# A change to a kernel

A Trainium2 kernel in Tile. Each change is traced through the code before it is run; then its result is given, and at the end why.

## The inputs

From the reference program:

~~~python
D_MODEL = 1024
BATCH = 1
SEQ = 1024
DEPTH = 2
GRID_W = 64
CTX_LEN = 256
N_MOD = 6
EPS = 1e-6
ROPE_THETA = 10000.0
BLOCK = 128
CONV_DIM = 512
MLA_HEADS = 8
MLA_Q_LORA = 256
MLA_KV_LORA = 128
MLA_NOPE = 64
MLA_ROPE = 32
MLA_V = 64
SWA_HEADS = 16
SWA_KV_HEADS = 4
SWA_HEAD_DIM = 64
WINDOW = 128
N_EXPERTS = 16
EC_CAPACITY = 2
D_FF_EXPERT = 1024
AB_SPLITS = [CONV_DIM, 2 * CONV_DIM, 3 * CONV_DIM, 3 * CONV_DIM + MLA_Q_LORA, 3 * CONV_DIM + MLA_Q_LORA + MLA_KV_LORA]
AB_IN = 3 * CONV_DIM + MLA_Q_LORA + MLA_KV_LORA + MLA_ROPE
AB_OUT = CONV_DIM + MLA_HEADS * MLA_V
SWA_QKV = (SWA_HEADS + 2 * SWA_KV_HEADS) * SWA_HEAD_DIM
N_EVEN = (DEPTH + 1) // 2
N_ODD = DEPTH // 2
kernel_name = "hybrid_dit_conv_mla_swa_ecmoe"
_drawn_inputs = setup_inputs
def setup_inputs(seed: int = 0) -> dict:
    key = jax.random.key(seed)
    ks = jax.random.split(key, 32)
    nrm = jax.random.normal
    D, F, E = D_MODEL, D_FF_EXPERT, N_EXPERTS
    f32 = jnp.float32
    return {
        "x": nrm(ks[0], (BATCH, SEQ, D), f32),
        "c": nrm(ks[1], (BATCH, D), f32),
        "ctx": nrm(ks[2], (BATCH, CTX_LEN, D), f32),
        "c_ctx": nrm(ks[3], (D,), f32),
        "mod_w": nrm(ks[4], (DEPTH, D, N_MOD * D), f32) * (0.5 * D ** -0.5),
        "mod_b": nrm(ks[5], (DEPTH, N_MOD * D), f32) * 0.01,
        "norm1_g": 1.0 + 0.01 * nrm(ks[6], (DEPTH, D), f32),
        "norm2_g": 1.0 + 0.01 * nrm(ks[7], (DEPTH, D), f32),
        "ab_w_in": nrm(ks[8], (N_EVEN, D, AB_IN), f32) * D ** -0.5,
        "conv_w": nrm(ks[9], (N_EVEN, 3, CONV_DIM), f32) * 3 ** -0.5,
        "conv_b": nrm(ks[10], (N_EVEN, CONV_DIM), f32) * 0.01,
        "mla_q_norm_g": 1.0 + 0.01 * nrm(ks[11], (N_EVEN, MLA_Q_LORA), f32),
        "mla_w_uq": nrm(ks[12], (N_EVEN, MLA_Q_LORA, MLA_HEADS * (MLA_NOPE + MLA_ROPE)), f32) * MLA_Q_LORA ** -0.5,
        "mla_kv_norm_g": 1.0 + 0.01 * nrm(ks[13], (N_EVEN, MLA_KV_LORA), f32),
        "mla_w_ukv": nrm(ks[14], (N_EVEN, MLA_KV_LORA, MLA_HEADS * (MLA_NOPE + MLA_V)), f32) * MLA_KV_LORA ** -0.5,
        "ab_w_out": nrm(ks[15], (N_EVEN, AB_OUT, D), f32) * AB_OUT ** -0.5,
        "swa_w_qkv": nrm(ks[16], (N_ODD, D, SWA_QKV), f32) * D ** -0.5,
        "swa_sink": nrm(ks[17], (N_ODD, SWA_HEADS), f32) * 0.5,
        "swa_w_out": nrm(ks[18], (N_ODD, SWA_HEADS * SWA_HEAD_DIM, D), f32) * (SWA_HEADS * SWA_HEAD_DIM) ** -0.5,
        "router_w": nrm(ks[19], (DEPTH, D, E), f32) * D ** -0.5,
        "exp_w_gate": nrm(ks[20], (DEPTH, E, D, F), f32) * D ** -0.5,
        "exp_w_up": nrm(ks[21], (DEPTH, E, D, F), f32) * D ** -0.5,
        "exp_w_down": nrm(ks[22], (DEPTH, E, F, D), f32) * F ** -0.5,
        "final_g": 1.0 + 0.01 * nrm(ks[23], (D,), f32),
    }
def setup_inputs(seed=0):
    import zlib
    import numpy as np
    out = dict(_drawn_inputs(seed))
    spreads = {}
    factors = {'ctx': 8.452,
     'mod_b': 4.027,
     'norm1_g': 22.716,
     'norm2_g': 64.0,
     'conv_b': 200.0,
     'mla_q_norm_g': 200.0,
     'mla_w_uq': 10.469,
     'mla_kv_norm_g': 200.0,
     'swa_sink': 8.0,
     'final_g': 200.0,
     'c_ctx': 3.152,
     'mla_w_ukv': 3.641,
     'swa_w_qkv': 2.741,
     'swa_w_out': 2.749}
    for name, (base, spread) in spreads.items():
        noise = np.random.default_rng([zlib.crc32(name.encode()), seed]).standard_normal(out[name].shape)
        drawn = base * np.exp(spread * noise) if base else spread * noise
        out[name] = __import__('jax').numpy.asarray(drawn.astype(out[name].dtype))
    for name, factor in factors.items():
        out[name] = (out[name] * factor).astype(out[name].dtype)
    return out
~~~

## The kernel

This version passes the check below. Parts that the changes do not touch are left out, as marked.

~~~python
import numpy as np
from contextlib import ExitStack, contextmanager
import concourse.bass as bass
from concourse import mybir
from concourse._compat import with_exitstack
from concourse.masks import make_identity
F32 = mybir.dt.float32
QUEUES = {mybir.EngineType.PE, mybir.EngineType.Activation, mybir.EngineType.DVE, mybir.EngineType.Pool, mybir.EngineType.SP}
F32R = mybir.dt.float32r
BF16 = mybir.dt.bfloat16
I32 = mybir.dt.int32
U32 = mybir.dt.uint32
AF = mybir.ActivationFunctionType
ALU = mybir.AluOpType
AX = mybir.AxisListType
# ... lines 16 to 20 left out
NT = NX + NC
TC = NC // 128
TX = NX // 128
TT = NT // 128
E = 16
# ... lines 26 to 34 left out
MLA_ORDER = [
    ("sum0", 1), ("T18", 2), ("S0a", 0), ("ob", 3), ("S0b", 0), ("eM1", 1), ("fin", 3), ("M", 0),
# ... lines 37 to 56 left out
def hybrid_block_kernel(ctx, tc, A, out, dbg=None, upto=99):
# ... lines 58 to 60 left out
    def sbuf(name, side=None):
        return tc.tile_pool(name=name, bufs=1, side=side, reuse_waits="tile")
    const = ctx.enter_context(sbuf("const"))
    dram = ctx.enter_context(tc.tile_pool(name="dram", bufs=1, space=DRAM))
    cur = {}
    @contextmanager
    def psum(name, **tags):
        with tc.tile_pool(name=name, bufs=1, space=PSUM, reuse_waits="tile") as p:
            old = dict(cur)
            cur.clear()
            cur.update(p=p, tags=tags)
            yield
            cur.clear()
            cur.update(old)
    def bank(tag, name):
        bufs, banks = cur["tags"][tag]
# ... lines 77 to 82 stand in the diff
    act.copy(identb, ident)
    rp = ctx.enter_context(sbuf("route"))
    router = {}
    modr = dram.tile([2, 2, 6 * D], F32, name="modr")
    yTd = dram.tile([8, 128, NT], F32, name="yTd")
# ... lines 88 to 97 left out
    def hilo(hi, lo, src):
        act.copy(hi, src)
# ... lines 100 to 134 left out
    def columns(c, rows, scratch, tag):
        n = len(rows) * 8
        for i, r in enumerate(rows):
            sp.dma_start(scratch[i * 8:i * 8 + 8, :], r.rearrange("(k p) -> k p", p=128))
        p = bank(tag, "pcol")
        pe.transpose(p[:, :n], scratch[:n, :], ident[:n, :n])
        act.copy(c, p[:, :n].rearrange("p (r k) -> p r k", k=8))
    class Ring:
        def __init__(self, raws):
            self.raws, self.turn = list(raws), 0
        def more(self, raws):
            self.raws, self.turn = list(raws) + self.raws[self.turn:] + self.raws[:self.turn], 0
        def less(self, pool_):
            self.raws = [r for r in self.raws[self.turn:] + self.raws[:self.turn] if r[0] is not pool_]
            self.turn = 0
        def tile(self, shape, dtype=F32):
            p, bufs = self.raws[self.turn]
            self.turn = (self.turn + 1) % len(self.raws)
            return p.tile(shape, dtype, tag="raw", bufs=bufs, name="raw")
    class Ahead:
        def __init__(self):
            self.st = ExitStack()
            self.pool = self.st.enter_context(sbuf("pre0"))
# ... lines 158 to 162 left out
        def load(self):
            self.raw = [self.read(ring.tile([128, 2, D]), c) for c in range(3)]
            self.first = [ring.tile([128, 2, D], F32R) for _ in range(2)]
# ... lines 166 to 174 left out
    def modulation(cs, l, part, pool_):
        pm = bank("C", "pm")
        for k in range(8):
# ... lines 178 to 182 left out
            w = ring.tile([128, 2048])
# ... lines 184 to 195 left out
    def steps(gen, n):
        for _ in range(n):
            next(gen, None)
    def transposes8(src, n=8):
        outs = []
        for b in range(0, n, 4):
            p = bank("B", "ptr")
# ... lines 203 to 206 left out
    def layer0_conv(hp, wp, cp):
        hT = [[hp.tile([128, 8, 256], F32R, name=f"hT{g}_{i}") for i in range(2)] for g in range(5)]
        csil = hp.tile([128, 16], F32, name="csil")
# ... lines 210 to 213 left out
        cs = hp.tile([128, 8, 2, 16], F32, name="cs")
        dve.tensor_copy(cs, csil.rearrange("p (k s) -> p k s", s=2).unsqueeze(3).to_broadcast([128, 8, 2, 16]))
        cols = hp.tile([128, 2, 2, 8], F32, name="cols0")
        ngc = hp.tile([128, 8], F32, name="ngc")
        class Group:
            def __init__(self, g):
                self.g, self.s, self.p = g, 1 if g == 0 else 0, {}
            def load(self):
                self.x = ring.tile([128, 2, D])
                sp.dma_start(self.x, A["xin"][self.g * 256:(self.g + 1) * 256, :].rearrange("(t p) n -> p t n", p=128))
            def norm(self):
                ss = cp.tile([128, 2], F32, tag="ssx", bufs=2, name="ssx")
                for i in range(2):
                    junk = cp.tile([128, D], F32, tag="junk", bufs=1, name="junk")
                    act.activation(junk, self.x[:, i], AF.Square, accum_out=ss[:, i:i + 1])
                r = rstd(cp, ss, 2, D, "rx")
                self.dg = cp.tile([128, 2, 128], F32, tag="dg", bufs=2, name="dg")
                for i in range(2):
                    dve.tensor_scalar(self.dg[:, i], ident, r[:, i:i + 1], None, op0=ALU.mult)
            def T(self, b, tag="B"):
                p = self.p[b] = bank(tag, "pxn")
                for k in range(2):
                    for i in range(2):
                        f = slice((b * 2 + k) * 128, (b * 2 + k + 1) * 128)
                        pe.matmul(p[:, k * 256 + i * 128:k * 256 + i * 128 + 128], self.x[:, i, f], self.dg[:, i],
                                  start=True, stop=True)
            def parts(self, b):
                for i in range(2):
                    k = b * 2 + i
                    p = self.p[b][:, i * 256:(i + 1) * 256]
                    hi, lo = hT[self.g][0][:, k], hT[self.g][1][:, k]
                    sc, sh = cols[:, self.s, 1, k:k + 1], cols[:, self.s, 0, k:k + 1]
                    act.activation(hi, p, AF.Identity, scale=sc, bias=sh)
                    h = cp.tile([128, 256], F32, tag="h", bufs=2, name="h")
                    dve.tensor_scalar(h, p, sc, sh, op0=ALU.mult, op1=ALU.add)
                    (pool if i else dve).tensor_sub(lo, h, hi.bitcast(F32))
        class Chunk:
            def __init__(self, c0, n):
                self.c0, self.n, self.raw, self.wh, self.wl = c0, n, [], [], []
            def load(self, i):
                raw = ring.tile([128, 4, self.n])
# ... lines 255 to 263 left out
        groups = [Group(g) for g in range(5)]
        first = modulation(cs, 0, 0, wp)
        groups[0].load()
        steps(first, 1)
        groups[0].norm()
        steps(first, 2)
        chunks[0].load(0)
        groups[0].T(0, "A")
        groups[0].T(1, "A")
        steps(first, 2)
        chunks[0].parts()
        chunks[0].parts()
        groups[0].T(2, "A")
        groups[0].T(3, "A")
        steps(first, 3)
        chunks[0].load(1)
        groups[1].load()
        pc = bank("B", "pcol")
        pe.transpose(pc[:, :8], ngr, ident[:8, :8])
        act.copy(ngc, pc[:, :8])
# ... lines 284 to 287 left out
        pc = bank("B", "pcol")
# ... lines 289 to 298 left out
        groups[0].parts(0)
        groups[0].parts(1)
        chunks[0].parts()
        chunks[0].parts()
        groups[0].parts(2)
        groups[0].parts(3)
        groups[1].norm()
        cw = cp.tile([128, 4, 4], F32, name="cw")
        sp.dma_start(cw, A["convp"])
        for g in range(2, 5):
            groups[g].load()
        rest = modulations(cs, [(0, 1), (0, 2), (1, 0), (1, 1), (1, 2)], wp)
        turn = [0]
        for j in range(4):
# ... lines 313 to 315 left out
            y = cp.tile([128, NT], F32, tag="y", bufs=1, name="y")
            for c in (0, NC + 1, NC + 2, NT + 3):
                dve.memset(z[:, c:c + 1], 0.0)
            def proj(f, g):
                p = bank("A", "pc")[:, :256]
# ... lines 321 to 329 stand in the diff
                yy = y[:, yo:yo + n]
                dve.tensor_scalar(yy, z[:, zo - 1:zo - 1 + n], cw[:, j, 0:1], None, op0=ALU.mult)
                dve.scalar_tensor_tensor(yy, z[:, zo:zo + n], cw[:, j, 1:2], yy, op0=ALU.mult, op1=ALU.add)
                dve.scalar_tensor_tensor(yy, z[:, zo + 1:zo + 1 + n], cw[:, j, 2:3], yy, op0=ALU.mult, op1=ALU.add)
            def gate(g, p):
                sl = slice(g * 256, (g + 1) * 256)
                dve.scalar_tensor_tensor(y[:, sl], y[:, sl], cw[:, j, 3:4], p, op0=ALU.add, op1=ALU.mult)
            for g in range(5):
                sl = slice(g * 256, (g + 1) * 256)
                nxt = groups[g + 1] if j == 0 and g < 4 else None
                z0 = 1 if g == 0 else 3 + g * 256
                def ahead(bs):
                    if nxt:
                        for b in bs:
# ... lines 344 to 360 stand in the diff
                    chunks[j + 1].load(1)
                    chunks[j + 1].parts()
                    chunks[j + 1].parts()
            taps(NC + 3, NC, NX)
            for g in range(1, 4):
# ... lines 366 to 374 left out
        return hT, chunks[4], rest
    def latents(lp, hT, w, rest, kvT, kT, latT):
        glat = lp.tile([128, 384], F32, name="glat")
        load_bcast(glat[:, :256], A["mla_q_norm_g"], 0, 256)
        load_bcast(glat[:, 256:], A["mla_kv_norm_g"], 0, 128)
        rc, rsn = [lp.tile([128, TX, 32], F32, name=n) for n in ("rc", "rsn")]
        for i, t in enumerate((rc, rsn)):
            sp.dma_start(t, A["rope32"][i].rearrange("(t p) c -> p t c", p=128))
        class Latent:
            def __init__(self, g):
                self.g = g
                self.ss = lp.tile([128, 4], F32, tag="ssl", bufs=2, name="ssl")
                self.p, self.q, self.lat = {}, {}, {}
            def M(self, i):
                p = self.p[i] = bank("A", "pl")[:, :416]
                for k in range(8):
                    mm3(p, hT[self.g][0][:, k, i * 128:i * 128 + 128], hT[self.g][1][:, k, i * 128:i * 128 + 128],
                        w.wh[k], w.wl[k], k == 0, k == 7)
            def sq(self, i):
                junk = lp.tile([128, 256], F32, tag="junk", bufs=1, name="junkl")
                act.activation(junk, self.p[i][:, :256], AF.Square, accum_out=self.ss[:, 2 * i:2 * i + 1])
                act.activation(junk[:, :128], self.p[i][:, 256:384], AF.Square, accum_out=self.ss[:, 2 * i + 1:2 * i + 2],
                               scale=float(np.sqrt(2.0)))
            def norm(self):
                r = rstd(lp, self.ss, 4, 256, "rl")
                for i in range(2):
                    t, p = self.g * 2 + i, self.p[i]
                    lat = self.lat[i] = lp.tile([128, 416], F32, tag="lat", bufs=4, name="lat")
                    kr = lat[:, 384:416]
                    if t < TC:
                        act.copy(kr, p[:, 384:416])
                    else:
                        t2 = lp.tile([128, 2, 32], F32, tag="krt", bufs=2, name="krt")
                        kv_ = p[:, 384:416].rearrange("p (a b q) -> p a b q", a=2, b=2)
                        sv = rsn[:, t - TC, :].rearrange("p (a b q) -> p a b q", a=2, b=2)
                        tv = t2[:, 1, :].rearrange("p (a b q) -> p a b q", a=2, b=2)
                        dve.tensor_tensor(t2[:, 0, :], p[:, 384:416], rc[:, t - TC, :], op=ALU.mult)
                        dve.tensor_tensor(tv[:, :, 0, :], kv_[:, :, 1, :], sv[:, :, 0, :], op=ALU.mult)
                        dve.tensor_tensor(tv[:, :, 1, :], kv_[:, :, 0, :], sv[:, :, 1, :], op=ALU.mult)
                        dve.tensor_add(kr, t2[:, 0, :], t2[:, 1, :])
                    dve.scalar_tensor_tensor(lat[:, :256], p[:, :256], r[:, 2 * i:2 * i + 1], glat[:, :256], op0=ALU.mult, op1=ALU.mult)
                    dve.scalar_tensor_tensor(lat[:, 256:384], p[:, 256:384], r[:, 2 * i + 1:2 * i + 2], glat[:, 256:],
                                             op0=ALU.mult, op1=ALU.mult)
            def T(self, i):
                q, lat = bank("B", "plt"), self.lat[i]
                for b in range(3):
                    pe.transpose(q[:, b * 128:(b + 1) * 128], lat[:, b * 128:(b + 1) * 128], ident)
                pe.transpose(q[:96, 384:512], lat[:, 320:416], ident)
                t = self.g * 2 + i
                ts = slice(t * 128, (t + 1) * 128)
                hilo(latT[0][:, :, ts], latT[1][:, :, ts], q[:, :256].rearrange("p (k t) -> p k t", t=128))
# ... lines 426 to 454 stand in the diff
                ring.less(rx)
            r_ = rs.enter_context(sbuf("l0r", side="right"))
            kvT = [r_.tile([128, NT], F32R, name=f"kvT{i}") for i in range(2)]
# ... lines 458 to 465 stand in the diff
        with sbuf("l0a") as ap_, sbuf("l0t") as tp:
            V = [ap_.tile([128, 8, 2, 64], F32R, name=f"V{t}") for t in range(TT)]
            wk = [ap_.tile([128, 512], F32R, name=f"wk{i}") for i in range(2)]
            kT.append([ap_.tile([96, NT], F32R, name=f"kT1_{i}") for i in range(2)])
            qT = {}
            class Head:
                def K(self, h, j, tag="O"):
                    kh, kl = kT[h % 2]
# ... lines 474 to 477 left out
                    if j in (0, 2, 4):
# ... lines 479 to 481 left out
                        mm3(o, wk[0][:, h * 64:(h + 1) * 64], wk[1][:, h * 64:(h + 1) * 64],
                            kvT[0][:, c0:c0 + n], kvT[1][:, c0:c0 + n], True, True)
                        self.ops.append((kh[:64, c0:c0 + n], kl[:64, c0:c0 + n], o))
                    if j in (1, 3, 4):
                        t0 = {1: 0, 3: 4, 4: 8}[j]
                        n = min(4, TT - t0)
# ... lines 488 to 491 left out
                        self.ops.append((qT[h][0][:, ts], qT[h][1][:, ts], p[:96, o0:o0 + n * 128]))
                def Khi(self):
                    for hi, lo, src in self.ops:
                        act.copy(hi, src)
                def Klo(self):
# ... lines 497 to 507 stand in the diff
                for i, t in enumerate((rc, rsn)):
                    sp.dma_start(t, A["rope32"][i].rearrange("(t p) c -> p t c", p=128))
                for i in range(2):
                    pool.tensor_copy(kT[1][i][64:96, :], kT[0][i][64:96, :].bitcast(F32))
                qtok = []
                for i in range(5):
                    q2 = ring.tile([128, 2, 8, 96])
                    qtok += [q2[:, 0], q2[:, 1]]
                sc = float(np.float32(96.0) ** np.float32(-0.5))
                def values(t):
                    ts = slice(t * 128, (t + 1) * 128)
                    p = bank("A", "pv")
                    mm3(p, kvT[0][:, ts], kvT[1][:, ts], wv[0], wv[1], True, True)
                    pv = p.rearrange("p (h d) -> p h d", d=64)
                    hilo(V[t][:, :, 0, :], V[t][:, :, 1, :], pv)
                def queries(t):
                    ts = slice(t * 128, (t + 1) * 128)
                    qt = qtok[t]
                    for c in range(2):
                        p = bank("A", "pq")[:, :384]
                        for k in range(2):
                            mm3(p, latT[0][:, k, ts], latT[1][:, k, ts],
                                wq[0][:, k, c * 384:(c + 1) * 384], wq[1][:, k, c * 384:(c + 1) * 384], k == 0, k == 1)
                        act.activation(qt[:, c * 4:(c + 1) * 4, :], p.rearrange("p (h d) -> p h d", d=96), AF.Copy, scale=sc)
                    if t >= TC:
                        t1 = qp.tile([128, 8, 32], F32, tag="t1", bufs=2, name="t1")
                        t2 = qp.tile([128, 8, 32], F32, tag="t2", bufs=2, name="t2")
# ... lines 535 to 538 left out
                        dve.tensor_tensor(t1, rot, rc[:, t - TC, :].unsqueeze(1).to_broadcast([128, 8, 32]), op=ALU.mult)
                        for b in range(2):
                            dve.tensor_tensor(t5[:, :, :, b, :], r5[:, :, :, 1 - b, :],
                                              s4[:, :, b, :].unsqueeze(1).to_broadcast([128, 8, 2, 8]), op=ALU.mult)
                        dve.tensor_add(rot, t1, t2)
                def head0(j):
# ... lines 545 to 558 stand in the diff
                head0(4)
            if "q0" in dbg:
                for t in range(TT):
                    pool.dma_start(dbg["q0"][t * 128:(t + 1) * 128], qtok[t])
            rq.close()
# ... lines 564 to 566 left out
            with sbuf("l0b") as bp, psum("l0s", S=(2, 2), M=(1, 1), T=(2, 1), O=(1, 1)):
                class Pair:
# ... lines 569 to 575 left out
                    def scores(self, o, u, c0, n):
                        t = self.g * 2 + u
                        qh, ql = qT[self.h]
                        kh, kl = kT[self.h % 2]
                        mm3(o, qh[:, t * 128:(t + 1) * 128], ql[:, t * 128:(t + 1) * 128],
                            kh[:, c0:c0 + n], kl[:, c0:c0 + n], True, True)
                    def M(self):
                        self.Mb = bank("M", "pm")
                        for u in range(2):
                            self.scores(self.Mb[:, u * 256:u * 256 + 256], u, self.nk - 256, 256)
                    def mxM(self):
                        dve.tensor_reduce(self.mxm, self.Mb.rearrange("p (u k) -> p u k", u=2), axis=AX.X, op=ALU.max, negate=True)
# ... lines 588 to 593 left out
                    def mx(self, u):
                        if self.g:
                            nm = self.sm[u][:, 2:3]
                            dve.tensor_reduce(nm, self.Sb[u], axis=AX.X, op=ALU.max, negate=True)
# ... lines 598 to 615 left out
                    def T(self, u, c):
                        if self.PT is None:
                            self.PT = [bp.tile([128, 10, 256], F32R, tag=f"pt{i}", bufs=2, name=f"pt{i}") for i in range(2)]
                        b0 = int(c)
                        n = min(4, self.nb - b0)
                        if n <= 0:
                            return
                        p = bank("T", "ppt")
                        for j in range(n):
                            pe.transpose(p[:, j * 128:(j + 1) * 128], self.P[u][:, (b0 + j) * 128:(b0 + j + 1) * 128], ident)
                        us = slice(u * 128, (u + 1) * 128)
                        self.last[u, c] = (self.PT[0][:, b0:b0 + n, us], self.PT[1][:, b0:b0 + n, us],
                                           p[:, :n * 128].rearrange("p (b q) -> p b q", q=128))
                    def hi(self, u, c):
                        if (u, c) in self.last:
                            hi, lo, pv = self.last[u, c]
                            act.copy(hi, pv)
# ... lines 633 to 636 left out
                    def N(self):
                        self.po = bank("O", "po")
                        for u in range(2):
                            pe.transpose(self.po[:64, 256 + u * 128:256 + (u + 1) * 128],
                                         self.sm[u][:, 0:1].to_broadcast([128, 64]), ident)
# ... lines 642 to 647 left out
                    def ob(self):
                        self.obt = bp.tile([64, 256], F32, tag="ob", bufs=2, name="ob")
                        act.copy(self.obt, self.po[64:128, :256])
                    def fin(self):
                        oo = bp.tile([64, 256], F32, tag="oo", bufs=2, name="oo")
                        dve.tensor_add(oo, self.po[:64, :256], self.obt)
                        dve.tensor_tensor(oo, oo, self.po[:64, 256:512], op=ALU.mult)
                        h, g = self.h, self.g
                        sp.dma_start(yTd[4 + h // 2, (h % 2) * 64:(h % 2) * 64 + 64, g * 256:(g + 1) * 256], oo)
# ... lines 657 to 663 stand in the diff
                        hn, hj = step // 5 + 1, step % 5
                        if step == 35:
                            pre.load()
                        if step == 40:
                            pre.load_y()
# ... lines 669 to 680 left out
        return pre
    class Weights:
        def __init__(self, l, ring, split):
            self.ring, self.split = ring, split
            self.more, self.less, self.tile = ring.more, ring.less, ring.tile
            self.raw, self.ready = [], []
            self.todo = []
            for e in range(E):
# ... lines 689 to 700 left out
        def parts(self, raw, eng=None):
            wh, wl = [self.split.tile(list(raw.shape), F32R, tag=t, bufs=4, name=t) for t in ("wh", "wl")]
            act.copy(wh, raw)
# ... lines 704 to 714 left out
    class OutWeights:
        def __init__(self, name, w_dram, bufs):
            self.st = ExitStack()
            self.pool = self.st.enter_context(sbuf(name))
# ... lines 719 to 755 left out
    class OutTile:
# ... lines 757 to 767 left out
        def hi(self):
            act.copy(self.yh, self.yT)
        def lo(self):
            dve.tensor_sub(self.yl, self.yT, self.yh.bitcast(F32))
        def M(self, n, ks):
            o, ns = self.o, slice(n * 512, (n + 1) * 512)
            if 0 in ks:
                self.pp[n] = bank("A", "pw")
            for k in ks:
                for a, b in ((self.yh, o.wl), (self.yh, o.wh), (self.yl, o.wh)):
                    pe.matmul(self.pp[n], a[:, k], b[k // 2][:, k % 2, ns], start=(k == 0 and b is o.wl),
                              stop=(k == 7 and a is self.yl))
                    yield
# ... lines 781 to 789 left out
        def sq(self, n):
            act.activation(self.pp[n], self.x[:, n * 512:(n + 1) * 512], AF.Square, accum_out=self.ss[:, n:n + 1])
        def norm(self):
            ss = self.wp.tile([128, 1], F32, tag="nss", bufs=2, name="nss")
            dve.tensor_add(ss, self.ss[:, 0:1], self.ss[:, 1:2])
            rstd(self.wp, ss, 1, D, "n", self.o.rr[self.s][:, self.i:self.i + 1])
# ... lines 796 to 803 left out
        def T(self, b):
            self.pt[b] = bank("B", "pxT")
            for j in range(4):
                pe.transpose(self.pt[b][:, j * 128:(j + 1) * 128], self.x[:, (b * 4 + j) * 128:(b * 4 + j + 1) * 128], ident)
        def copy(self, b):
            if b == 0:
                self.xT = self.wp.tile([128, 8, 128], F32, tag="xT", bufs=1, name="xT")
            act.copy(self.xT[:, b * 4:b * 4 + 4, :], self.pt[b].rearrange("p (k t) -> p k t", t=128))
        def R(self):
            lg = self.o.lg
            if self.s not in lg:
                lg[self.s] = bank("C", "lg")
            c0 = self.i * E
            for k in range(8):
                pe.matmul(lg[self.s][:, c0:c0 + E], self.xT[:, k], router[self.o.l, self.s][0][:, k], start=k == 0, stop=k == 7)
    def mixer_out(l, w_out, res_x, res_c, h2x_, acc_x_, routed, W):
        with sbuf("ow") as wp, psum("owp", A=(4, 1), B=(2, 1), C=(2, 1)), tc.manual_schedule(engines=QUEUES):
            o = Out(l, w_out, res_x, res_c, h2x_, acc_x_, W, wp)
            tiles = [OutTile(o, t) for t in list(range(TC, TT)) + ([0, 1] if l == 0 else [])]
# ... lines 823 to 840 left out
            def steps(j):
# ... lines 842 to 844 left out
                if y:
                    y.xn(1)
                    y.keep()
                    y.sq(1)
# ... lines 849 to 852 left out
                m0, m1 = x.M(0, range(8)), x.M(1, range(8))
                if j == 0:
                    for k in range(0, 8, 2):
                        yield from x.M(0, range(k, k + 2))
                        yield from x.M(1, range(k, k + 2))
                    x.xn(0)
                    x.sq(0)
                    z.hi()
                    z.lo()
                    x.T(0)
                    x.copy(0)
# ... lines 864 to 867 left out
                y.T(1)
                if not y.s:
                    y.norm()
                y.copy(1)
# ... lines 872 to 884 left out
                x.sq(0)
# ... lines 886 to 888 left out
                x.T(0)
                x.copy(0)
# ... lines 891 to 900 left out
            def last(y):
                y.xn(1)
                y.keep()
                y.sq(1)
                y.T(1)
                if not y.s:
                    y.norm()
                y.copy(1)
# ... lines 909 to 914 left out
            for j in range(8):
                run(steps(j))
                if j == 1:
                    W.load(W.first)
            if l == 0:
                rest = steps(8)
                take(rest, 15)
                def more():
                    yield from rest
                    yield from steps(9)
                    yield from last(tiles[9])
            else:
                rest = last(tiles[7])
                next(rest)
                def more():
                    yield from rest
# ... lines 931 to 939 left out
            if l == 0:
                W.convert(1, pool)
                for y in tiles[8:]:
                    y.norm()
# ... lines 944 to 959 left out
    def load_routers(tag, l, ss, scratch):
        rw = scratch[:, 0].rearrange("p (k e) -> p k e", e=E)
        sp.dma_start(rw, A["router_w"][l].rearrange("(k p) e -> p k e", p=128))
        for i, s in enumerate(ss):
            c = scratch[:, 1 + 2 * i, :24].rearrange("p (r k) -> p r k", k=8)
            columns(c, [mod_row(l, s, 4), A["norm2_g"][l], mod_row(l, s, 3)], scratch[:, 2 + 2 * i], tag)
# ... lines 966 to 976 stand in the diff
        lv = lg[:, :nt * E].rearrange("p (t e) -> p t e", e=E)
        m = wp.tile([128, nt], F32, tag=f"rm{s}", name="rm")
        aff = (rp if s else wp).tile(W, F32, tag=f"raff{s}", name="raff")
        dve.tensor_tensor(aff, lv, rr[:, :nt].unsqueeze(2).to_broadcast(W), op=ALU.mult)
        yield
        dve.tensor_tensor(aff, aff, router[l, s][1].unsqueeze(1).to_broadcast(W), op=ALU.add)
        yield
        dve.reduce_max(m, aff, axis=AX.X)
        yield
        dve.tensor_tensor(aff, aff, m.unsqueeze(2).to_broadcast(W), op=ALU.subtract)
        act.activation(aff, aff, AF.Exp)
        yield
        dve.reduce_sum(m, aff, axis=AX.X)
# ... lines 990 to 992 left out
        dve.tensor_tensor(aff, aff, m.unsqueeze(2).to_broadcast(W), op=ALU.mult)
        yield
        return aff
    def route_ctx(wp, aff):
        cap = 2 * NC // E
        work = [wp.tile([E, NC], F32, tag="cwork", bufs=2, name="work") for i in range(2)]
        p = bank("B", "paf")
        for j in range(TC):
            pe.transpose(p[:E, j * 128:(j + 1) * 128], aff[:, j, :], ident)
        act.copy(work[0], p[:E, :NC])
        val = wp.tile([E, cap], F32, name="cval")
        ids = wp.tile([E, cap], U32, name="cids")
# ... lines 1005 to 1011 left out
        idf = wp.tile([E, cap], F32, name="cidf")
        dve.tensor_copy(idf, ids)
        p = bank("B", "pidx")
        gi = rp.tile([128, E], I32, tag="cgi", name="cgi")
        gv = rp.tile([128, E], F32, tag="cgv", name="cgv")
        gg = rp.tile([128, 4], I32, tag="cgg", name="cgg")
        for j in range(4):
            js = slice(32 * j, 32 * j + 32)
            pe.matmul(p[js, :E], idf, ident[:E, :E], start=True, stop=True)
            pe.matmul(p[js, E:2 * E], val, ident[:E, :E], start=True, stop=True)
        for j in range(4):
            js = slice(32 * j, 32 * j + 32)
            dve.tensor_scalar(gi[js, :], p[js, :E], 4.0, float(j), op0=ALU.mult, op1=ALU.add)
            dve.tensor_copy(gg[js, :], p[js, j:E:4])
        dve.tensor_copy(gv, p[:, E:2 * E])
        return gi, gv, gg
    def route_x(wp, lg, rr, l, tk, routed):
        aff = yield from softmax_experts(wp, lg, rr, TX, l, 0)
        p = bank("B", "paf")
        pe.transpose(p[:, :128], aff.rearrange("p t e -> p (t e)"), ident)
        work = [wp.tile([128, 128], F32, tag="rwork", bufs=2, name="work") for _ in range(2)]
        act.copy(work[0], p[:, :128])
# ... lines 1034 to 1046 left out
        act.copy(pair[:, :, 0], val)
# ... lines 1048 to 1053 left out
        while n > 16:
            n //= 2
            b = wp.tile([max(n, 32), 128], F32, tag="rb", bufs=2, name="rb")
# ... lines 1057 to 1077 left out
        tau = wp.tile([E, 1], F32, name="tau")
        dve.tensor_reduce(tau, c, axis=AX.X, op=ALU.min)
        yield
        p = bank("B", "ptau")
        pe.transpose(p[:, :E], tau.to_broadcast([E, 128]), ident[:E, :E])
        tm = wp.tile([128, E], F32, name="tm")
        sc = wp.tile([128, 6], F32, name="rsc")
        tc_, g, q, x1, cn = [sc[:, i:i + 1] for i in range(5)]
        dve.tensor_tensor(tm, p[:, :E], tk[:, 384:400], op=ALU.mult)
        yield
        dve.reduce_sum(tc_, tm, axis=AX.X)
        yield
        cm = wp.tile([128, 128], F32, tag="rb", bufs=2, name="rcm")
# ... lines 1091 to 1094 left out
        p = bank("B", "pcn")
# ... lines 1096 to 1103 left out
        p = bank("B", "poff")
        pe.matmul(p[:, :256], cn.to_broadcast([128, 128]), tk[:, 128:384], start=True, stop=True)
        ind = wp.tile([128, 112], F32, tag="rb", bufs=2, name="rind")
# ... lines 1107 to 1110 left out
        dve.reduce_sum(tm, ind.rearrange("p (t e) -> p e t", e=E), axis=AX.X)
        yield
        flat = rp.tile([128, E], I32, tag="flat", name="flat")
        dve.tensor_tensor(flat, tk[:, 400:416], tm, op=ALU.subtract)
        yield
        def look_up(e):
            gp = rp.tile([128, 2], F32, tag="gp", bufs=4, name="gp")
            pool.indirect_dma_start(out=gp, out_offset=None, in_=lists[l],
                                    in_offset=bass.IndirectOffsetOnAxis(ap=flat[:, e:e + 1], axis=0))
# ... lines 1120 to 1149 left out
    def moe(l, h2x_, acc_x_, routed, W, gates2, extra, last, early=None, then=None):
        gi, gv = {}, {}
        with sbuf("moe") as mp, psum("mop", A=(4, 1), B=(2, 1), C=(2, 1)):
# ... lines 1153 to 1279 left out
    def layer1_mixer(st1, last, load_qkv, w_qkv, cols, x_first):
        with sbuf("l1w") as wp, psum("l1p", A=(4, 1), B=(2, 1), C=(2, 1)):
# ... lines 1282 to 1291 left out
            class Tile:
# ... lines 1293 to 1321 left out
                def sq(self):
                    self.xr = wp.tile([128, D], F32, tag="xr", bufs=2, name="xr")
                    self.ss = wp.tile([128, 1], F32, tag="ss", bufs=3, name="ss")
                    act.activation(self.xr, self.xt, AF.Square, accum_out=self.ss)
                def norm(self):
                    r = rstd(wp, self.ss, 1, D, "r")
                    act.activation(self.xr, self.xt, AF.Copy, scale=r[:, 0:1])
                def T(self):
                    self.pt = transposes8(self.xr)
                    self.hh = wp.tile([128, 8, 128], F32R, tag="hh", bufs=2, name="hh")
                    self.hl = wp.tile([128, 8, 128], F32R, tag="hl", bufs=2, name="hl")
# ... lines 1333 to 1342 left out
                def M(self, steps, *cols_):
                    if 0 in steps:
                        for c in cols_:
                            self.pp[c] = bank("A", "pqkv")
                    for k in steps:
                        for c in cols_:
                            cc = slice(c * 512, (c + 1) * 512)
                            mm3(self.pp[c], self.hh[:, k], self.hl[:, k], wh[k][:, cc], wl[k][:, cc], k == 0, k == 7)
# ... lines 1351 to 1381 left out
            with tc.manual_schedule(engines=QUEUES):
# ... lines 1383 to 1411 left out
                for j in range(TT):
                    x = tiles[j]
                    x1_, x2 = tiles[j + 1:j + 2], tiles[j + 2:j + 3]
                    def turn():
# ... lines 1416 to 1433 left out
                    for y in x2:
                        y.add()
                        y.sq()
                        y.norm()
                    x.kv()
                    if not x.s:
                        if j:
                            x.M(range(8), 0)
                        if j in (1, 8):
                            turn()
                        x.q(0)
                        if j:
                            x.M(range(8), 1)
# ... lines 1447 to 1449 left out
        pre = OutWeights("pre1", A["swa_w_out"], 4)
        with sbuf("l1a") as ap_, sbuf("l1k", side="right") as kp, psum("l1s", S=(2, 2), B=(2, 1), O=(1, 1), R=(1, 1)):
            kT = [ap_.tile([128, 4, NT], F32R, name=f"k1T{i}") for i in range(2)]
            V = []
            for t in range(TT):
# ... lines 1455 to 1464 left out
                for i in range(2):
                    p = bank("B", "pkt")
# ... lines 1467 to 1469 left out
                    (act.copy if i else dve.tensor_copy)(kT[i][:, :, ts], p.rearrange("p (h t) -> p h t", t=128))
# ... lines 1471 to 1473 left out
            act.copy(mkb, mk)
# ... lines 1475 to 1479 left out
            def q_block(i):
# ... lines 1481 to 1483 left out
                (pool.tensor_copy if i else act.copy)(qq[:, :, 0, :], qt)
                (pool if i else dve).tensor_sub(qq[:, :, 1, :], qt, qq[:, :, 0, :].bitcast(F32))
                yTs[i] = ap_.tile([128, 8, 128], F32, tag="yT", bufs=2, name="yT1")
            class Unit:
# ... lines 1488 to 1497 left out
                def Q(self):
                    self.qp = bank("B", "pqT")
                    for j in range(4):
                        pe.transpose(self.qp[:, j * 128:(j + 1) * 128].bitcast(F32R),
                                     qqs[self.i][:, self.kv * 4 + j].rearrange("p i d -> p (i d)"), identr)
                def Qh(self):
                    self.qT = ap_.tile([128, 4, 128], F32R, tag="qT", bufs=2, name="qT1")
                    act.copy(self.qT, self.qp.rearrange("p (h t) -> p h t", t=128))
                def S(self, h):
# ... lines 1507 to 1510 left out
                    for n in range(2):
                        pe.matmul(pc, q, kT[1 - n][:, kv, :NC], start=n == 0, stop=n == 1)
                    for n in range(2):
                        pe.matmul(pl, q, kT[1 - n][:, kv, l0:l0 + nl], start=n == 0, stop=False)
# ... lines 1515 to 1517 left out
                def mx(self, h):
                    hd = self.kv * 4 + h
                    nm = self.nm[:, h:h + 1]
                    dve.tensor_reduce(nm, self.Sb[h][:, NC:NC + self.nk], axis=AX.X, op=ALU.max, negate=True)
# ... lines 1522 to 1526 left out
                def T(self, h):
                    p = bank("B", "ppt1")
                    for j in range(4):
                        pe.transpose(p[:, j * 128:(j + 1) * 128], self.P[h][:, j * 128:(j + 1) * 128], ident)
                    if self.PT is None:
                        self.PT = [ap_.tile([128, 5, 4, 128], F32R, tag=f"pt{n}", bufs=2, name="pt1") for n in range(2)]
                    self.last["i", h] = [t[:, 0:4, h, :] for t in self.PT] + [p.rearrange("p (b q) -> p b q", q=128)]
                def V(self, h):
                    if self.nb == 5:
                        p = bank("B", "ppv1")
# ... lines 1537 to 1539 left out
                def hi(self, h, k="i"):
                    if (k, h) in self.last:
                        hi, lo, src = self.last[k, h]
                        act.copy(hi, src)
# ... lines 1544 to 1558 left out
                def N(self):
                    self.pr = bank("R", "pr1")
                    for h in range(4):
                        pe.transpose(self.pr[:64, h * 128:(h + 1) * 128], self.sm[:, h:h + 1].to_broadcast([128, 64]), ident)
# ... lines 1563 to 1571 left out
                def ob(self):
                    self.o1 = ap_.tile([64, 512], F32, tag="ob", bufs=2, name="ob1")
                    act.copy(self.o1, self.po[64:128, :])
                def ot(self):
                    self.o2 = ap_.tile([64, 512], F32, tag="ot", bufs=2, name="ot1")
                    act.copy(self.o2, self.po[:64, :])
# ... lines 1578 to 1590 left out
            with tc.manual_schedule():
                q_block(0)
                for step in range(len(units) + depth):
                    if step == 2:
                        pre.load(4)
# ... lines 1596 to 1602 left out
                            run_token(p, name)
        if "att1" in dbg:
            for j in range(8):
                pool.dma_start(dbg["att1"][j], yTd[j, :, NC:])
        return pre
# ... lines 1608 to 1614 stand in the diff
        split = st.enter_context(sbuf("split0", side="right"))
        W = Weights(0, ring, split)
        W.first = 3
        gates2 = load_gates2(0, split)
        routed = {}
        mixer_out(0, pre, lambda t: A["xin"][NC + t * 128:NC + (t + 1) * 128, :],
                  lambda t: A["xin"][t * 128:(t + 1) * 128, :], h2x, acc_x, routed, W)
        pre.close()
        if upto < 5:
            return
        last = Last(st1.enter_context(sbuf("last0")))
        w_qkv = []
        cols = last.pool.tile([128, 5, 8], F32, name="cols")
        def early():
            scratch = W.tile([128, 16, 128])
            columns(cols, [mod_row(1, 0, 0), mod_row(1, 1, 0), mod_row(1, 0, 1), mod_row(1, 1, 1), A["norm1_g"][1]],
                    scratch[:, 15], "B")
            for s in range(2):
                dve.scalar_tensor_tensor(cols[:, 2 + s], cols[:, 2 + s], 1.0, cols[:, 4], op0=ALU.add, op1=ALU.mult)
            load_routers("B", 1, (0,), scratch)
        def load_qkv():
            raw = ring.tile([128, 1536])
# ... lines 1637 to 1640 left out
        def ahead():
            raw = ring.tile([128, 2, D])
            tc.keep_in_program_order(sp.dma_start(raw, acc_x[0:256, :].rearrange("(t p) n -> p t n", p=128)))
            x_first.update({TC + i: raw[:, i] for i in range(2)})
            for _ in range(4):
                load_qkv()
        moe(0, h2x, acc_x, routed, W, gates2, 2, last, early, ahead)
    if upto < 5.5:
        return
    pre = layer1_mixer(st1, last, load_qkv, w_qkv, cols, x_first)
    if upto < 7:
        return
    with ExitStack() as st:
        ring = st.enter_context(sbuf("ring1", side="right"))
        W = Weights(1, Ring([(ring, 3)] * 3 + [(pre.pool, 4)] * 4), ring)
        W.first = 7
        gates2 = load_gates2(1, ring)
        routed = {}
        mixer_out(1, pre, lambda t: x1[t * 128:(t + 1) * 128, :], None, h2x1, acc_x1, routed, W)
        with sbuf("fin") as fp:
            last = Last(fp)
            moe(1, h2x1, acc_x1, routed, W, gates2, 2, last)
            with psum("finp", F=(8, 1)):
# ... lines 1664 to 1688 left out
    pre.close()
def _tables(dim):
# ... lines 1691 to 1697 left out
    c = np.concatenate([np.cos(ar), np.cos(ar), np.cos(ac), np.cos(ac)], axis=1)
    s = np.concatenate([-np.sin(ar), np.sin(ar), -np.sin(ac), np.sin(ac)], axis=1)
    return np.stack([c, s]).astype(f32)
def _layout(i):
    f = {}
    f["xin"] = np.concatenate([i["ctx"][0], i["x"][0]], axis=0)
    f["cvec"] = np.stack([i["c"][0].reshape(8, 128).T, i["c_ctx"].reshape(8, 128).T], axis=2).reshape(128, 16)
# ... lines 1705 to 1709 left out
    f["convp"] = np.concatenate([i["conv_w"][0], i["conv_b"]], axis=0).reshape(4, 4, 128).transpose(2, 1, 0)
# ... lines 1711 to 1715 left out
    f["w_qkv"] = np.concatenate([i["swa_w_qkv"][0][:, :1024], i["swa_w_qkv"][0][:, 1024:]], axis=1)
# ... lines 1717 to 1727 left out
    t, e, e16 = te // E, te % E, np.arange(E)
    same = e[:, None] == e[None, :]
    f["route"] = np.concatenate([same, same & (t[:, None] < t[None, :]), same & (t[:, None] == t[None, :] - 1),
                                 e[:, None] == e16[None, :], e16[None, :] * 128 + te[:, None],
                                 te[:, None], t[:, None] * 128], axis=1).astype(np.float32)
    return {k: np.ascontiguousarray(v) for k, v in f.items()}
def kernel(**inputs):
# ... lines 1735 to 1738 left out
    arrays, A = {}, {}
    for name, a in _layout({k: np.asarray(v) for k, v in inputs.items()}).items():
        arrays[f"in_{name}_dram"] = a
        A[name] = nc.dram_tensor(f"in_{name}_dram", a.shape, mybir.dt.from_np(a.dtype), kind="ExternalInput").ap()
# ... lines 1743 to 1747 left out
~~~

## The check

Each version is built for the chip and then run in the instruction-level simulator with its race detector on. The run must end, and the outputs must be finite and agree with the reference within bounds. A version can fail by a data race, a semaphore race, a deadlock, NaN or inf, wrong values, a read of memory that it has not written, or a refusal by the build. The simulator fills memory that was never written with NaN and refuses most reads of bytes that still belong to an earlier tile. Tile gives a tile its slot at its first write; tiles of one tag take their slots in the order in which the code first writes them, while other ready work may be reordered; a deadlock over slots is found when the kernel is built.

## Change 1, to the kernel above

~~~diff
--- before.py
+++ after.py
@@ -77,6 +77,8 @@
         return cur["p"].tile([128, 512 * banks], F32, tag=tag, bufs=bufs, name=name)
     ident = const.tile([128, 128], F32, name="ident")
     make_identity(nc, ident)
+    ones = const.tile([128, 1], F32, name="ones")
+    dve.memset(ones, 1.0)
     identr = const.tile([128, 128], F32R, name="identr")
     act.copy(identr, ident)
     identb = const.tile([128, 128], BF16, name="identb")
@@ -321,9 +323,9 @@
                 for k in range(8):
                     mm3(p, w.wh[k][:, f * 128:(f + 1) * 128], w.wl[k][:, f * 128:(f + 1) * 128],
                         hT[g][0][:, k, :], hT[g][1][:, k, :], k == 0, k == 7)
-                if j:
+                if j or g > 1:
                     turn[0] += 1
-                    if turn[0] % 3:
+                    if turn[0] % 4:
                         next(rest, None)
                 return p
             def taps(zo, yo, n):
@@ -344,17 +346,23 @@
                             nxt.T(b)
                         for b in bs:
                             nxt.parts(b)
+                if g:
+                    ahead((0, 1))
                 act.copy(gcs[:, sl], proj(1, g))
+                if g:
+                    ahead((2, 3))
                 p = proj(2, g)
-                ahead((0, 1))
+                if not g:
+                    ahead((0, 1))
                 dve.tensor_tensor(z[:, z0:z0 + 256], p, gcs[:, sl], op=ALU.mult)
-                if g == 0:
+                if not g:
                     p = proj(0, 0)
+                    ahead((2, 3))
+                if j == 0 and g < 3:
+                    groups[g + 2].norm()
+                if not g:
                     taps(1, 0, NC)
                     gate(0, p)
-                ahead((2, 3))
-                if j == 0 and g < 3:
-                    groups[g + 2].norm()
                 if g == 1:
                     chunks[j + 1].load(0)
                 if g == 3:
@@ -426,29 +434,27 @@
                 hilo(kvT[0][:, ts], kvT[1][:, ts], q[:, 256:384])
                 hilo(kT[0][64:96, ts], kT[1][64:96, ts], q[64:96, 384:512])
         lats = [Latent(g) for g in range(5)]
-        for g in range(6):
-            x, y = lats[g] if g < 5 else None, lats[g - 1] if g else None
+        for g in range(5):
+            x, y = lats[g], lats[g - 1] if g else None
+            if g == 2:
+                load_routers("B", 0, (0, 1), scratch)
             for i in range(2):
-                if x:
-                    x.M(i)
-                    x.sq(i)
+                x.M(i)
+                x.sq(i)
                 if y:
                     y.T(i)
-            if x:
+            if g < 4:
                 x.norm()
-                steps(rest, 2)
-            if g == 1:
-                load_routers("B", 0, (0, 1), ring.tile([128, 16, 128]))
-            if g == 3:
+            if g == 0:
                 steps(rest, 99)
+                scratch = ring.tile([128, 16, 128])
                 raws = ring.tile([128, 2, 768]), ring.tile([128, 1024])
                 sp.dma_start(raws[0], A["mla_w_uq"].rearrange("(k p) c -> p k c", p=128))
                 sp.dma_start(raws[1], A["w_ukv"])
-        return raws
+        return raws, lats[4]
     def layer0_mixer():
         rs = ExitStack()
-        with psum("l0p", A=(4, 1), B=(2, 1), C=(2, 1)), tc.manual_schedule(engines=QUEUES), \
-                sbuf("l0h") as hp, sbuf("l0w") as wp:
+        with psum("l0p", A=(4, 1), B=(2, 1), C=(2, 1)), sbuf("l0h") as hp, sbuf("l0w") as wp:
             with sbuf("l0c") as cp, sbuf("rawx", side="right") as rx:
                 ring.more([(rx, 3)] * 3)
                 hT, chunk, rest = layer0_conv(hp, wp, cp)
@@ -458,8 +464,8 @@
             kT = [[r_.tile([96, NT], F32R, name=f"kT0_{i}") for i in range(2)]]
             rq = ExitStack()
             latT = [rq.enter_context(sbuf(f"l0n{i}", side="right")).tile([128, 2, NT], F32R, name=f"latT{i}") for i in range(2)]
-            with sbuf("l0l") as lp:
-                raws = latents(lp, hT, chunk, rest, kvT, kT[0], latT)
+            lp = rq.enter_context(sbuf("l0l", side="right"))
+            raws, tail = latents(lp, hT, chunk, rest, kvT, kT[0], latT)
         raw1 = st1.enter_context(sbuf("raw1"))
         ring.more([(raw1, 2)] * 2)
         pre = Ahead()
@@ -497,11 +503,12 @@
                     for hi, lo, src in self.ops:
                         dve.tensor_sub(lo, src, hi.bitcast(F32))
             hd = Head()
-            with sbuf("l0q") as qp, psum("l0v", A=(5, 1), B=(2, 1)), tc.manual_schedule(engines=QUEUES):
+            with sbuf("l0q") as qp, psum("l0v", A=(4, 1), B=(2, 1), C=(2, 1)):
                 rawq, rawk = raws
                 wv = [qp.tile([128, 512], F32R, name=f"wv{i}") for i in range(2)]
                 wq = [qp.tile([128, 2, 768], F32R, name=f"wq{i}") for i in range(2)]
                 hilo(wv[0], wv[1], rawk[:, 512:])
+                tail.norm()
                 hilo(wk[0], wk[1], rawk[:, :512])
                 hilo(wq[0], wq[1], rawq)
                 rc, rsn = [qp.tile([128, TX, 32], F32, name=n) for n in ("rc2", "rsn2")]
@@ -545,14 +552,16 @@
                     hd.K(0, j, "B")
                     hd.Khi()
                     hd.Klo()
-                for t in range(3):
+                for t in range(5):
                     values(t)
+                for i in range(2):
+                    tail.T(i)
                 head0(0)
                 head0(2)
                 for t in range(TT):
                     queries(t)
-                    if t + 3 < TT:
-                        values(t + 3)
+                    if t + 5 < TT:
+                        values(t + 5)
                     if t == 5:
                         head0(1)
                 head0(3)
@@ -657,7 +666,7 @@
                 pairs = [(h, g) for h in range(8) for g in range(5)]
                 depth = max(k for _, k in MLA_ORDER)
                 obj = {}
-                with tc.manual_schedule():
+                if True:
                     for step in range(len(pairs) + depth):
                         if step < len(pairs):
                             obj[step] = Pair(*pairs[step])
@@ -966,11 +975,12 @@
             dve.scalar_tensor_tensor(c[:, 0], c[:, 0], 1.0, c[:, 1], op0=ALU.add, op1=ALU.mult)
             ra = rp.tile([128, 8, E], F32, tag="rA", bufs=2, name="rA")
             dve.tensor_tensor(ra, rw, c[:, 0].unsqueeze(2).to_broadcast([128, 8, E]), op=ALU.mult)
+            sh = scratch[:, 2 + 2 * i].rearrange("p (k e) -> p k e", e=E)
+            dve.tensor_tensor(sh, rw, c[:, 2].unsqueeze(2).to_broadcast([128, 8, E]), op=ALU.mult)
             pb = bank(tag, "prb")
-            for k in range(8):
-                pe.matmul(pb[:, :E], c[:, 2, k:k + 1].to_broadcast([128, 128]), rw[:, k], start=k == 0, stop=k == 7)
+            pe.matmul(pb[:, :128], ones.to_broadcast([128, 128]), scratch[:, 2 + 2 * i], start=True, stop=True)
             rb = rp.tile([128, E], F32, tag="rB", bufs=2, name="rB")
-            act.copy(rb, pb[:, :E])
+            dve.reduce_sum(rb, pb[:, :128].rearrange("p (k e) -> p e k", e=E), axis=AX.X)
             router[l, s] = ra, rb
     def softmax_experts(wp, lg, rr, nt, l, s):
         W = [128, nt, E]
@@ -1608,7 +1618,8 @@
     st1 = ExitStack()
     raw0 = st1.enter_context(sbuf("raw0"))
     ring = Ring([(raw0, 3)] * 3)
-    pre = layer0_mixer()
+    with tc.manual_schedule(engines=QUEUES):
+        pre = layer0_mixer()
     if upto < 4:
         return
     with ExitStack() as st:
~~~

### Trace

1. The hunks, in order.
- `ones` [128,1] F32 in `const`, by `dve.memset`.
- `proj`: `rest` now also advances at j=0 for g>1, three times in four.
- Conv loop: `ahead` (bank tag B) and `groups[g+2].norm()` (tag `dg`) move.
- `latents`: the loop ends at g=4; `norm` is skipped for g=4, and its `T` calls drop out. The router scratch is taken at g=0 and used at g=2. `lats[4]` is returned.
- `layer0_mixer`: the inner `manual_schedule` is dropped; `l0l` moves to the right side under `rq`.
- `l0v`: A goes from 5 to 4 and C=(2,1) is added. `tail.norm()` goes after the `wv` split; five `values` and then `tail.T(0)`, `tail.T(1)` come before `head0(0)`.
- `with tc.manual_schedule()` becomes `if True:`, with one `manual_schedule(engines=QUEUES)` around `layer0_mixer()`.
- `load_routers`: eight matmuls become a product, one matmul with `ones`, and a reduce.

2. `ones`. It is written right after `make_identity`, long before the first `load_routers`. `ones.to_broadcast([128, 128])` is a 128-column F32 stationary operand and `scratch[:, 2 + 2 * i]` a [128,128] F32 moving operand. The output is 128 columns, 512 bytes, inside one bank. The product sums over partitions, and `reduce_sum` over "p e k" adds the eight k groups, so `rb` equals the old sum for each e. The reduce reads PSUM on VectorE, which is allowed. The operands are legal and the algebra agrees.

3. Does `sh` overwrite something still needed? It lies over `scratch[:, 2 + 2 * i]`, the staging area that `columns` fills and transposes. The values wanted afterwards are in `c = scratch[:, 1 + 2 * i, :24]`, a different row: i=0 uses rows 1 and 2, i=1 uses rows 3 and 4, and `rw` is row 0. The transpose has read row 2 before `sh` is traced, so Tile orders the write. No overlap.

4. Router scratch timing. At g=0 the loop runs `steps(rest, 99)`, then `scratch = ring.tile(...)`, then two raws. After `ring.less(rx)` only raw0 with 3 slots remains: scratch plus two raws make three. At g=2 `scratch` is bound, and the modulation rows were finished at g=0. Is the name set before use? Yes, g=0 precedes g=2.

5. Conv loop at j=0. g=0: `ahead((0,1))` and `ahead((2,3))` use groups[1], whose norm was issued before the loop; then `groups[2].norm()`. g=1: `ahead` uses groups[2]; then `groups[3].norm()`. g=3: `ahead` uses groups[4], normed at g=2. g=4 has no `nxt`. The `dg` tag has two slots: groups[2] takes one while groups[1] has finished its T calls. B has two banks, and each `ahead` pair writes two and then reads both in `parts`. `hT[g]` is complete at the end of trip g-1, before `proj(1, g)` reads it. The order holds.

6. `rest` starting at j=0, g=2: ring slots could matter, since `modulation` takes `w` from the same ring. By that point groups[1] and groups[2] have finished their T calls, and groups[3] and groups[4] finish at g=2 and g=3. The bodies of `modulations` are left out, so no cycle can be shown; nothing printed closes one.

7. `latents`, last trips. g=3: x=lats[3], y=lats[2]; `M`, `sq`, `T` of group 2, then `norm` of group 3. g=4: x=lats[4], y=lats[3]; `M`, `sq`, `T` of group 3, no norm. So tokens 0:1024 of `latT`, `kvT` and `kT[0][64:96]` are written, and 1024:1280 (t = 8, 9) are not, until `tail.T`.

8. `tail.norm()` reads `self.p[i]`, two A banks of `l0p`, after that pool has closed. `l0v` has the same layout of 4+2+2 banks. The read is traced before the first `bank("A", "pv")`. Whether Tile keeps a released bank's reader in its dependencies does not show in the printed lines; the Trainium skill does not say. Left open.

9. SBUF lifetimes for the tail: `glat`, `rc`, `rsn`, `ss` and `lat` are in `lp`, now held by `rq`, which closes at `rq.close()` after `queries`. `latT`, `kvT` and `kT[0]` are still open. `hT` and `w` are not used by `norm` or `T`. Alive.

10. Who reads columns 1024:1280 in the `l0v` block, in program order? `values(0..4)` read `kvT` up to column 640. `head0(0)` and `head0(2)` come after `tail.T`, as do `queries(8)`, `queries(9)`, `values(8)`, `values(9)` and `head0(4)`. These are all in order.

11. One further reader is in the unchanged lines ahead of them: `pool.tensor_copy(kT[1][i][64:96, :], kT[0][i][64:96, :].bitcast(F32))`. It stands after the `rc2`/`rsn2` loads and before `qtok`, so before `values` is called and before `tail.T(i)`. It takes all NT = 1280 columns. The only printed writer of `kT[0][64:96]` is `hilo(kT[0][64:96, ts], kT[1][64:96, ts], ...)` in `Latent.T`, where the local `kT` is the hi/lo pair. For t = 8 and 9 this now runs after the copy.

12. Does anything close this? Tile draws dependencies from trace order: the copy depends on the writes for t = 0..7 only, and `tail.T`'s writes become write-after-read on the copy. Manual scheduling does not change that order. So the Pool copy reads `kT[0][i][64:96, 1024:1280]`, 32 partitions by 256 columns in both hi and lo, before any write. `kT[0]` is a fresh tile in `l0r`, on the right side where `rawx` had been. Those bytes are either never written or still belong to an earlier tile. No later line repairs `kT[1]`: `Head.K` writes `kh[:64, ...]` only. Odd heads would use the bad rope rows for keys 1024:1279.

13. Ranking. The copy's unwritten read is certain on every schedule and comes early in `l0v`. The closed-pool PSUM read of step 8 and the ring order of step 6 are only possible faults. If the read is let through, NaN or wrong scores in odd heads would follow. The forecast is a refused read of unwritten or foreign bytes in `kT[0]` by the Pool copy.

Verdict before the run: it reads memory that it has not written, or goes out of bounds (chance of passing: 4 in 100).

### Result

The version read memory that it had not written, or went out of bounds.

~~~text
RuntimeError: Attempt to read data for sbuf tensor kT0_0_2588 (id: 224) accessed memory that's potentially conflicting with
  - raw_2536 (line 155, id: 217)
~~~

## Trying a fix

Step 11 found it: `kT0_0_2588` is `kT[0][0]`, whose columns 1024:1280 the copy reads before `tail.T` writes them; `raw_2536` is the earlier tile on those bytes. The copy must follow both `tail.T` calls, since `tail.T` needs `ident` transposes queued after five `values`.

~~~diff
--- before.py
+++ after.py
@@ -515,6 +515,4 @@
                 for i, t in enumerate((rc, rsn)):
                     sp.dma_start(t, A["rope32"][i].rearrange("(t p) c -> p t c", p=128))
-                for i in range(2):
-                    pool.tensor_copy(kT[1][i][64:96, :], kT[0][i][64:96, :].bitcast(F32))
                 qtok = []
                 for i in range(5):
@@ -557,4 +555,6 @@
                 for i in range(2):
                     tail.T(i)
+                for i in range(2):
+                    pool.tensor_copy(kT[1][i][64:96, :], kT[0][i][64:96, :].bitcast(F32))
                 head0(0)
                 head0(2)
~~~

The copy now depends on all ten tiles' writes of `kT[0][i][64:96]`, so every column is written before it is read, and `kT[1]` is first needed by head 1, later. No tile or slot is added. The remaining risk is a fault that the refusal hid: the `tail.norm` read of banks from the closed `l0p`, or wrong values in later code. The version already built, which speaks against a slot deadlock. Chance of passing: 84 in 100.

The patched version passed the check.

The run confirms that the copy's old place was the fault and that nothing behind it fails the check; the patched version was not run on a chip. The patch cures the fault and keeps every hunk. The try's "since `tail.T` needs `ident` transposes" is no reason: the copy must follow because it takes all 1280 columns.

## Why change 1 failed

The rule that decides the case comes from the check's description: most reads of bytes that still belong to an earlier tile are refused. Before the change, `for g in range(6)` ran `y.T(i)` for all five groups inside `latents`, so the copy's columns all had a writer ahead of it.

By the printed code a chip would be harmed too (not run): stale values would enter the rope rows of `kT[1]`, which odd heads use through `kT[h % 2]`.

The trace in hindsight. Step 11 decided it; step 7's count of tokens 0:1024 written and step 12's 32 partitions by 256 columns hold.

Step 12's "No later line repairs `kT[1]`" goes further than the print, since some of `Head.K` is left out. Step 6 rested on the left-out bodies of `modulations`, and step 8 was left open on what becomes of a closed pool's banks. The patched version keeps both unchanged, so the check accepts them; that settles nothing about the chip.

To carry over. When the last trip of a producer loop is deferred to a later block, list every reader of the bytes which that trip writes, between the old place and the new one, unchanged lines included, and move each behind the deferred writes. A reader of other columns of the tile, as `values(0)` to `values(4)` are of `kvT`, may stay.
